# A change to a kernel

A Trainium2 kernel in raw Bass. Each change is traced through the code before it is run; then its result is given, and at the end why.

## The inputs

From the reference program:

~~~python
D_MODEL = 1024
BATCH = 1
SEQ = 1024
DEPTH = 1
CHUNK = 64
HEAD_DIM = 64
SWA_Q_HEADS = 8
SWA_KV_HEADS = 2
SWA_GROUP = SWA_Q_HEADS // SWA_KV_HEADS
SWA_WIDTH = SWA_Q_HEADS * HEAD_DIM
SWA_KV_WIDTH = SWA_KV_HEADS * HEAD_DIM
SWA_WINDOW = 128
SWA_WINDOW_CHUNKS = SWA_WINDOW // CHUNK
SB_HEADS = 8
SB_WIDTH = SB_HEADS * HEAD_DIM
SB_BLOCK = 128
ROPE_THETA = 10000.0
LN_EPS = 1e-5
DEEPNORM_ALPHA = (2.0 * DEPTH) ** 0.25
DEEPNORM_BETA = (8.0 * DEPTH) ** -0.25
COL_SIZES = (SWA_WIDTH, SWA_KV_WIDTH, SWA_KV_WIDTH, SWA_WIDTH,
             SB_WIDTH, SB_WIDTH, SB_WIDTH, SB_WIDTH,
             D_MODEL, D_MODEL)
IN_WIDTH = sum(COL_SIZES)
kernel_name = "hybrid_swa_sink_stickbreaking_gated_deepnorm"
_drawn_inputs = setup_inputs
def setup_inputs(seed: int = 0) -> dict:
    key = jax.random.key(seed)
    ks = jax.random.split(key, 9)
    f32 = jnp.float32
    x = jax.random.normal(ks[0], (BATCH, SEQ, D_MODEL), f32)
    w_in = jax.random.normal(ks[1], (DEPTH, D_MODEL, IN_WIDTH), f32) * D_MODEL ** -0.5
    b_in = 0.02 * jax.random.normal(ks[2], (DEPTH, IN_WIDTH), f32)
    sinks = 0.5 * jax.random.normal(ks[3], (DEPTH, SWA_Q_HEADS), f32)
    w_up_a = jax.random.normal(ks[4], (DEPTH, SWA_WIDTH, D_MODEL), f32) * (SWA_WIDTH ** -0.5) * DEEPNORM_BETA
    w_up_b = jax.random.normal(ks[5], (DEPTH, SB_WIDTH, D_MODEL), f32) * (SB_WIDTH ** -0.5) * DEEPNORM_BETA
    w_out = jax.random.normal(ks[6], (DEPTH, D_MODEL, D_MODEL), f32) * (D_MODEL ** -0.5) * DEEPNORM_BETA
    ln_g = 1.0 + 0.02 * jax.random.normal(ks[7], (DEPTH, D_MODEL), f32)
    ln_b = 0.02 * jax.random.normal(ks[8], (DEPTH, D_MODEL), f32)
    return {"x": x, "w_in": w_in, "b_in": b_in, "sinks": sinks, "w_up_a": w_up_a,
            "w_up_b": w_up_b, "w_out": w_out, "ln_g": ln_g, "ln_b": ln_b}
def setup_inputs(seed=0):
    import zlib
    import numpy as np
    out = dict(_drawn_inputs(seed))
    spreads = {}
    factors = {'b_in': 8.0, 'sinks': 8.0, 'w_up_a': 4.056, 'ln_g': 2.862, 'ln_b': 2.991}
    for name, (base, spread) in spreads.items():
        noise = np.random.default_rng([zlib.crc32(name.encode()), seed]).standard_normal(out[name].shape)
        drawn = base * np.exp(spread * noise) if base else spread * noise
        out[name] = __import__('jax').numpy.asarray(drawn.astype(out[name].dtype))
    for name, factor in factors.items():
        out[name] = (out[name] * factor).astype(out[name].dtype)
    return out
~~~

## The kernel

This version passes the check below. Parts that the changes do not touch are left out, as marked.

~~~python
from contextlib import ExitStack
import numpy as np
import concourse.bass as bass
from concourse import mybir
F32 = mybir.dt.float32
F32R = mybir.dt.float32r
ACT = mybir.ActivationFunctionType
ALU = mybir.AluOpType
AX_X = mybir.AxisListType.X
P = 128
SEQ = 1024
D = 1024
# ... lines 13 to 15 left out
HALF = 512
CHUNK = 64
NCHUNK = SEQ // CHUNK
# ... lines 19 to 23 left out
K_A, V_A = 0, 1
PAIR_TILES = 2
N_PAIRS = 20
UP_0 = PAIR_TILES + 2 * N_PAIRS
W_OUT = UP_0 + KT
N_TILES = W_OUT + KT
Q_PAIRS, G_PAIRS, MG_PAIR = (0, 1), (2, 3), 12
# ... lines 31 to 45 stand in the diff
def pair_kq(p):
    return 5 if p == 0 else 4 + 2 * p
def tile_of(sp, m):
    return PAIR_TILES + 2 * sp + m
def up_tile(j):
    return UP_0 + j
def whole(n):
    return n if n < PAIR_TILES else n - 2 * N_PAIRS
def raw_buffer(n):
    return n if n < PAIR_TILES else (n - UP_0) % 4
def raw_loads(n):
    return sum(raw_buffer(m) == raw_buffer(n) for m in (K_A, V_A, *range(UP_0, n + 1)) if m <= n)
# ... lines 58 to 64 stand in the diff
    j = s % 4
    return (7 - j, j + 1) if small else (j, 8 - j)
# ... lines 67 to 70 left out
def slots(s):
    at = 2 * STEP_0 + NP * s
    return (at, at + 1), (at + 2,), (at + 3, at + 4), (at + 5,), (at + 6,)
def completed(s, slot):
    return [i // 2 for i in slots(s)[slot] if i % 2]
# ... lines 76 to 89 stand in the diff
    return order
RING = ring_order()
# ... lines 92 to 96 left out
def mma3(pe, out, w_hi, w_lo, x_hi, x_lo, first, last, goes_on=False):
    pe.matmul(out, w_hi, x_hi, start=first, stop=False, skip_group_check=goes_on)
    pe.matmul(out, w_hi, x_lo, start=False, stop=False, skip_group_check=goes_on)
    return pe.matmul(out, w_lo, x_hi, start=False, stop=last, skip_group_check=goes_on)
def build(nc, xt, xn, w, bias, cos, sin, sinks, ln_g, ln_b, out):
    with ExitStack() as ctx:
        def sb(name, shape, dt=F32, where=ctx):
            return where.enter_context(nc.sbuf_tensor(name, shape, dt))
        def sem(name):
            return ctx.enter_context(nc.semaphore(name))
        def halves(t):
            return t.rearrange("p (a b) -> p a b", a=2)
        def half(h):
            return slice(HALF * h, HALF * (h + 1))
# ... lines 111 to 113 left out
        w_hi = sb("w_hi", [P, 2, D], F32R)
        w_lo = sb("w_lo", [P, 2, D], F32R)
        raw = sb("raw", [P, 2, D])
# ... lines 117 to 128 left out
        with ExitStack() as a0:
            xr = sb("xr", [P, KT, SEQ], F32, a0)
            angles = sb("angles", [P, 2, SEQ], F32, a0)
            sw = sb("sw", [P, 2, HALF], F32, a0)
            ka = sb("ka", [P, SEQ], F32, a0)
            qa01 = sb("qa01", [P, NCHUNK, 2, CHUNK], F32, a0)
        cos_t, sin_t = angles[:, 0, :], angles[:, 1, :]
# ... lines 136 to 174 left out
        def quarter(t, kh, nh):
            return t[:, 4 * kh:4 * kh + 4, half(nh)]
        op_hi = [quarter(x_hi, kh, nh) for kh, nh in ((0, 0), (1, 0), (1, 1), (0, 1))]
        op_lo = [quarter(x_lo, kh, nh) for kh, nh in ((0, 0), (1, 0), (1, 1), (0, 1))]
        op_hi += [t_ops[:, t, 0] for t in range(3)]
        op_lo += [t_ops[:, t, 1] for t in range(3)]
        def x_raw(kh, nh, i):
            return xr[:, 4 * kh + 2 * i:4 * kh + 2 * i + 2, half(nh)]
# ... lines 183 to 192 stand in the diff
        def branch(k):
            return o_t[:, k, :] if k < KT - 1 else o_b1[:]
        def ring_slot(t, q):
            return t[:, q // 2 % 2, half(q % 2)]
        def part_of(q):
            which = ORDER[q % NP]
            if which == 6:
                return w_x[:]
            m, kh = {1: (0, 0), 2: (0, 1), 3: (0, 1), 7: (0, 0), 5: (1, 0), 4: (1, 1)}[which]
            return raw[:, m, half(kh)]
# ... lines 203 to 217 left out
        x_in = [sem(f"x_in{k}") for k in range(2 * KT)]
        raw_in = [sem(f"raw_in{i}") for i in range(4)]
        a11_in, a12_in, a2_in = sem("a11_in"), sem("a12_in"), sem("a2_in")
        const_in = sem("const_in")
        first_in = [sem(f"first_in{i}") for i in range(2)]
        first_hi, first_lo = sem("first_hi"), sem("first_lo")
        rope_in, ln_in = sem("rope_in"), sem("ln_in")
        xn_in = [sem(f"xn_in{i}") for i in range(2)]
        out_done = [sem(f"out_done{i}") for i in range(2)]
        masks, eps_set, ones_set, sink_set = sem("masks"), sem("eps_set"), sem("ones_set"), sem("sink_set")
        x_hi_done, x_lo_done = sem("x_hi_done"), sem("x_lo_done")
        hi_done, lo_done = sem("hi_done"), sem("lo_done")
        half_done, v_read = sem("half_done"), sem("v_read")
        swapped, k_cos, sin_mul, rope_done = sem("swapped"), sem("k_cos"), sem("sin_mul"), sem("rope_done")
        swap_in, cos_mul = [sem(f"swap_in{b}") for b in range(4)], sem("cos_mul")
        t_raw = {t: sem(f"t_raw{t}") for t in range(1, 5)}
        t_hi = {t: sem(f"t_hi{t}") for t in range(1, 5)}
        t_lo = {t: sem(f"t_lo{t}") for t in range(1, 5)}
        part_hi, part_lo, w_sum, product_done = sem("part_hi"), sem("part_lo"), sem("w_sum"), sem("product_done")
        bank_read, block_sum, block_sig = sem("bank_read"), sem("block_sum"), sem("block_sig")
        tp_done, tp_free = sem("tp_done"), sem("tp_free")
        za_done, za_max, za_bias, za_exp, za_sum, za_p = (
            sem("za_done"), sem("za_max"), sem("za_bias"), sem("za_exp"), sem("za_sum"), sem("za_p"))
        oa_done, oa_free, oa_out = sem("oa_done"), sem("oa_free"), [sem(f"oa_out{i}") for i in range(2)]
        gate_out = [sem(f"gate_out{i}") for i in range(4)]
        z_done, keep_set, beta_set = sem("z_done"), sem("keep_set"), sem("beta_set")
        keep_cut, beta_cut, scanned, w_ready = sem("keep_cut"), sem("beta_cut"), sem("scanned"), sem("w_ready")
        turned, turned_out, o_done, o_set = sem("turned"), sem("turned_out"), sem("o_done"), sem("o_set")
        gate_sig, gate_set, ob_out = sem("gate_sig"), sem("gate_set"), sem("ob_out")
        sig_out = [sem(f"sig_out{i}") for i in range(8)]
        sig_in = [sem(f"sig_in{i}") for i in range(2)]
        o_back, gate_in, ga_sig, ga_mul, ga_set = (
            [sem(f"o_back{k}") for k in range(KT - 1)], sem("gate_in"), sem("ga_sig"), sem("ga_mul"), sem("ga_set"))
        oh_done, ol_done = sem("oh_done"), sem("ol_done")
        up_done, ya_mul, yb_mul, m_set = sem("up_done"), sem("ya_mul"), sem("yb_mul"), sem("m_set")
        mh_done, ml_done, wo_hi, wo_lo = sem("mh_done"), sem("ml_done"), sem("wo_hi"), sem("wo_lo")
        r_psum, r_set, ln_chain, ln_var, ln_std, ln_nb, ln_norm, ln_out = (
            sem("r_psum"), sem("r_set"), sem("ln_chain"), sem("ln_var"), sem("ln_std"),
            sem("ln_nb"), sem("ln_norm"), sem("ln_out"))
        ln_gain, ln_last = sem("ln_gain"), sem("ln_last")
        block = ctx.enter_context(nc.Block())
        def wait_block(eng, i, m, nh):
# ... lines 260 to 278 stand in the diff
                sp.dma_start(raw[:, 1, :], w[tile_of(i, 1)]).then_inc(a2_in, 16)
            def swap_halves(i, b):
                m, nh = BLOCKS[b]
                wait_block(sp, i, m, nh)
                if i == Q_PAIRS[0] and b == 0:
                    sp.wait_ge(t_lo[2], 2)
                    sp.wait_ge(t_lo[4], 2)
                if i == Q_PAIRS[1]:
                    sp.wait_ge(rope_done, rope_at(i - 1, b) + 1)
                for q in range(4):
                    o = 32 * (q ^ 1)
                    sp.dma_start(other_half(b)[o:o + 32, :].rearrange("p (c t) -> p c t", t=CHUNK),
                                 qa[i][32 * q:32 * q + 32, 8 * nh:8 * nh + 8, m, :]).then_inc(swap_in[b], 16)
# ... lines 292 to 296 left out
            def window_store(j):
                sp.wait_ge(oa_free, 2 * j + 2)
                sp.dma_start(o_d[0:GROUP][:, :, P * j:P * (j + 1)].rearrange("a p t -> p a t"),
                             oa_st[:, j % 2]).then_inc(oa_out[j % 2], 16)
            def merge_gate_store(i, m, nh):
                at = 4 * (i % 2) + 2 * m + nh
# ... lines 303 to 309 stand in the diff
                    sp.wait_ge(o_done, 2 * STEPS)
                    sp.wait_ge(o_set, 2 * STEPS)
                    for i in range(2):
                        sp.wait_ge(oa_out[i], 16 * NCHUNK // 4)
                    sp.wait_ge(ob_out, 16 * (PAIRS - 1))
                sp.dma_start(o_t[:, k, :], o_d[k]).then_inc(o_back[k], 16)
            def gate_back(a):
# ... lines 317 to 319 left out
                else:
                    sp.wait_ge(ga_set, a)
# ... lines 322 to 328 stand in the diff
                    sp.wait_ge(lo_done, whole(n - 4) + 1)
                else:
                    sp.wait_ge(wo_lo, n - 4 - W_OUT)
# ... lines 332 to 344 stand in the diff
                if i >= MG_PAIR and pos in (3, 6):
                    for b in {3: (0,), 6: (1, 2, 3)}[pos]:
                        merge_gate_store(i, *BLOCKS[b])
            sp.dma_start(raw[:, 0, half(0)], w[0][:, half(0)]).then_inc(first_in[0], 16)
            for h in range(2):
                for k in range(KT):
                    if h == 0 and k == 2:
                        sp.dma_start(raw[:, 0, half(1)], w[0][:, half(1)]).then_inc(raw_in[0], 16)
                    sp.dma_start(xr[:, k, half(h)], xt[k][:, half(h)]).then_inc(x_in[KT * h + k], 16)
                if h == 0:
                    sp.dma_start(raw[:, 1, half(0)], w[1][:, half(0)]).then_inc(first_in[1], 16)
                    sp.dma_start(raw[:, 1, half(1)], w[1][:, half(1)]).then_inc(raw_in[1], 16)
                    for dst, src in ((bias_c, bias), (sink_c, sinks)):
                        sp.dma_start(dst[:], src).then_inc(const_in, 16)
# ... lines 359 to 365 stand in the diff
            for c in range(NCHUNK + 4):
                if c < NCHUNK + 3:
                    after(WINDOW_1 + c)
                if c >= 5 and c % 2 == 1:
                    window_store((c - 5) // 2)
            for q in range(window_end, STEP_0):
                after(q)
            for s in range(STEPS):
                for place in range(5):
                    for q in completed(s, place):
                        after(q)
                    if s % 4 == 0 and s > 0 and place == 2:
                        p = s // 4 - 1
# ... lines 379 to 386 stand in the diff
                if q % NP == 4 and q // NP - MG_PAIR - 3 in range(GROUP):
                    output_back(q // NP - MG_PAIR - 3)
                if q % NP == 6 and q // NP - MG_PAIR - 3 in range(KT - 1 - GROUP):
                    output_back(GROUP + q // NP - MG_PAIR - 3)
                if q in (LAST_PAIR - 3, LAST_PAIR - 1):
                    load_w(UP_0 + 2 + (q - LAST_PAIR + 3) // 2)
                if q % NP == 5 and q // NP - MG_PAIR - 2 in range(1, GROUP):
# ... lines 394 to 433 left out
        def _(pool):
            pool.memset(ident[:], 0.0).then_inc(ones_set, 1)
            pool.wait_ge(ones_set, 1)
            pool.affine_select(out=ident[:], in_=ident[:], compare_op=ALU.not_equal, fill=1.0, base=0,
                               pattern=[[-1, P]], channel_multiplier=1).then_inc(masks, 1)
            def low_weights(n):
                pool.wait_ge(hi_done, whole(n) + 1)
# ... lines 441 to 450 stand in the diff
                n = min(P, P * unit(s, small)[1] - 1)
                for h in range(2):
                    pool.wait_ge(keep_set, 2 * i + h + 1)
                    kp_d = kp[:, h, 0:n]
                    pool.affine_select(out=kp_d, in_=kp_d, compare_op=ALU.is_gt, fill=1.0, base=0,
                                       pattern=[[1, n]], channel_multiplier=-1).then_inc(keep_cut, 1)
                pool.wait_ge(beta_set, i + 1)
# ... lines 458 to 475 stand in the diff
            for s in range(SB - 1):
                if s >= 2:
                    pool.wait_ge(out_done[s % 2], 32 * (s // 2))
                for h in range(2):
                    y = o_t[:, 2 + s % 2, half(h)]
                    pool.wait_ge(ln_norm, 2 * s + h + 1)
                    pool.tensor_tensor(y, o_t[:, s % 2, half(h)], g_bc[:, half(h)], ALU.mult).then_inc(ln_gain, 1)
                    pool.wait_ge(ln_gain, 2 * s + h + 1)
                    pool.tensor_tensor(y, y, b_bc[:, half(h)], ALU.add).then_inc(ln_out, 1)
        @block.scalar
        def _(act):
            def b_of(n, lo=0, hi=P):
                return bias_c[lo:hi, n:n + 1]
            def tile_used(n):
                if n < UP_0:
                    act.wait_ge(product_done, N_PRODUCTS - 2 * (UP_0 - 1 - n))
                else:
                    act.wait_ge(up_done, n - UP_0 + 1)
            def weight_hi(n):
                act.wait_ge(raw_in[raw_buffer(n)], 16 * raw_loads(n))
                tile_used(n - 2)
                act.activation(w_hi[:, ring_half(n), :], raws[raw_buffer(n)], ACT.Copy).then_inc(hi_done, 1)
            def part_high(q):
                i, which = q // NP, ORDER[q % NP]
                if which == 1:
                    act.wait_ge(a11_in, 16 * (i + 1))
                elif which == 2:
                    act.wait_ge(a12_in, 16 * (i + 1))
# ... lines 504 to 510 stand in the diff
                    act.wait_ge(product_done, q - 3)
                act.activation(ring_slot(w_hi, q), part_of(q), ACT.Copy).then_inc(part_hi, 1)
            def keys_swap(h):
                act.wait_ge(half_done, halves_done(K_A, h))
                for q in range(4):
                    o = 32 * (q ^ 1)
                    act.activation(sw[o:o + 32, h, :], ps[32 * q:32 * q + 32, 2 + h, :], ACT.Identity,
                                   bias=b_of(K_A, 32 * q, 32 * q + 32)).then_inc(swapped, 1)
# ... lines 519 to 525 left out
            def sum_hi(t):
                if t == 4:
                    act.wait_ge(half_done, 4)
                for i in range(2):
                    act.wait_ge(t_raw[t], i + 1)
                    act.activation(op_hi[SUM_OP[t]][:, 2 * i:2 * i + 2, :], x_raw(*SUM_AT[t], i),
                                   ACT.Copy).then_inc(t_hi[t], 1)
            def room(i, pos):
                m, nh = {0: (0, 0), 2: (0, 1), 4: (1, 1), 6: (1, 0)}[pos]
                if i == Q_PAIRS[1] and pos == 0:
                    act.wait_ge(t_lo[1], 2)
                    act.wait_ge(t_lo[3], 2)
                if i == G_PAIRS[0]:
                    if pos == 0:
                        act.wait_ge(t_lo[2], 2)
                    elif pos == 6:
                        act.wait_ge(rope_done, rope_at(Q_PAIRS[1], 3) + 1)
                    else:
                        act.wait_ge(rope_done, 2)
                if i == G_PAIRS[1]:
                    act.wait_ge(gate_out[GATE_SLOT[m, nh]], 16)
                for p in range(PAIRS):
                    if i == pair_kq(p) and pos == 0:
                        if p == 0:
                            act.wait_ge(rope_done, rope_at(Q_PAIRS[1], 3) + 1)
                            for m in range(2):
                                act.wait_ge(gate_out[GATE_SLOT[m, 1]], 16 * len(G_PAIRS))
                        else:
                            act.wait_ge(za_done, NCHUNK)
# ... lines 555 to 576 left out
                if i >= MG_PAIR + 2:
                    act.wait_ge(sig_out[4 * (i % 2) + 2 * m + nh], 16 * ((i - MG_PAIR) // 2))
            def read_bank(q):
# ... lines 580 to 582 left out
                if pos % 2:
                    e = 3 * i + pos // 2
                    if e >= 2:
                        act.wait_ge(block_sum, sums_after(e - 2))
                    act.activation(tmp[:, e % 2, :], bank, ACT.Copy).then_inc(bank_read, 1)
                else:
                    m, nh = {0: (0, 0), 2: (0, 1), 4: (1, 1), 6: (1, 0)}[pos]
                    room(i, pos)
                    ends = i >= MG_PAIR and pos == 6
                    act.activation(block_at(i, m, nh), like_block(i, bank), ACT.Sigmoid if ends else ACT.Identity,
# ... lines 593 to 599 stand in the diff
                act.wait_ge(gate_in, 16 * (a + 1))
# ... lines 601 to 605 left out
            def branch_hi(k):
                act.wait_ge(product_done, LAST_PAIR + k // 2 + 1)
# ... lines 608 to 611 left out
                else:
                    act.wait_ge(o_set, 2 * STEPS)
                act.activation(r_of(op_hi, k), halves(branch(k)), ACT.Copy).then_inc(oh_done, 1)
            def window_group(i):
# ... lines 616 to 626 left out
                ins.then_inc(tp_free, 1)
            def gate_b_sigmoid(p):
                i = pair_vg(p)
                for h in range(2):
                    wait_block(act, i, 1, h)
                    if p == 0 and h == 0:
                        for k in range(2):
                            act.wait_ge(oa_out[k], 16 * NCHUNK // 4)
                    if p > 0:
                        act.wait_ge(gate_set, 2 * (p - 1) + h + 1)
                    act.activation(sig_g[:, h, :], o_b[p % 2][:, half(h)], ACT.Sigmoid).then_inc(gate_sig, 1)
            def after(q):
                read_bank(q)
                split_next(q)
# ... lines 641 to 654 stand in the diff
                    for k in (2 * pos, 2 * pos + 1):
                        branch_hi(k)
                if q == N_PRODUCTS - 3:
                    weight_hi(UP_0)
# ... lines 659 to 671 left out
            sum_hi(1)
            sum_hi(3)
            part_high(0)
            part_high(1)
            sum_hi(2)
            keys_swap(1)
            value_half(1)
            part_high(2)
            sum_hi(4)
            for q in range(WINDOW_1):
                after(q)
            act.wait_ge(t_lo[2], 2)
            act.wait_ge(t_lo[4], 2)
            for c in range(NCHUNK + 3):
                if c >= 3:
                    i = c - 3
                    rows = P if i < NCHUNK - 1 else CHUNK
# ... lines 689 to 691 left out
                    act.activation(prob_t[0:rows, i % 2, :], ps[0:rows, 6, :],
                                   ACT.Copy).then_inc(tp_free, 1)
# ... lines 694 to 717 left out
            def turned_values(p):
                if p == 1:
                    act.wait_ge(gate_out[GATE_SLOT[1, 0]], 16 * len(G_PAIRS))
                for g in range(2):
                    at = RING_AT["v", p, g]
                    act.wait_ge(turned, ring_count(at, False) + 1)
                    act.activation(v_n[p % 2][:, 4 * g:4 * g + 4, :].rearrange("p a d -> p (a d)"),
                                   ps[:, 6 + at % 2, :], ACT.Copy).then_inc(turned_out, 1)
            def betas(s, small):
# ... lines 727 to 735 left out
                act.activation(bt[:, :, 0:w], z_both[:, :, 0:w], ACT.Sigmoid,
# ... lines 737 to 744 stand in the diff
                    read_bank(q)
# ... lines 746 to 748 left out
                    split_next(q)
# ... lines 750 to 760 stand in the diff
                for q in completed(s, 3):
# ... lines 762 to 765 left out
                for q in completed(s, 4):
                    after(q)
# ... lines 768 to 772 left out
            def merged_hi(k):
                act.wait_ge(m_set, 2 * k + 2)
                act.wait_ge(product_done, N_PRODUCTS)
# ... lines 776 to 802 left out
        def _(dve):
# ... lines 804 to 807 left out
            def sum_raw(t):
                for i in range(2):
                    o = x_raw(*SUM_AT[t], i)
                    if t == 1:
                        dve.wait_ge(x_lo_done, 2 * KT)
                        dve.tensor_tensor(o, x_raw(0, 1, i), o, ALU.subtract).then_inc(t_raw[t], 1)
                    elif t == 3:
                        dve.wait_ge(t_raw[1], i + 1)
                        dve.tensor_tensor(o, x_raw(1, 1, i), o, ALU.subtract).then_inc(t_raw[t], 1)
                    elif t == 2:
                        dve.wait_ge(t_raw[3], i + 1)
                        dve.tensor_tensor(o, o, x_raw(0, 0, i), ALU.subtract).then_inc(t_raw[t], 1)
                    else:
                        dve.wait_ge(t_raw[2], i + 1)
                        dve.tensor_tensor(o, o, x_raw(1, 1, i), ALU.subtract).then_inc(t_raw[t], 1)
            def sum_lo(t):
                for i in range(2):
                    dve.wait_ge(t_hi[t], i + 1)
                    at = SUM_OP[t]
                    part = slice(2 * i, 2 * i + 2)
                    dve.tensor_tensor(op_lo[at][:, part, :], x_raw(*SUM_AT[t], i), op_hi[at][:, part, :].bitcast(F32),
                                      ALU.subtract).then_inc(t_lo[t], 1)
            def rotate_keys(h):
                k_ = ka[:, half(h)]
                dve.wait_ge(swapped, 4 * (h + 1))
                dve.scalar_tensor_tensor(out=k_, in0=ps[:, 2 + h, :], scalar=bias_c[:, K_A:K_A + 1],
                                         in1=cos_t[:, half(h)], op0=ALU.add, op1=ALU.mult).then_inc(k_cos, 1)
                dve.tensor_tensor(sw[:, h, :], sw[:, h, :], sin_t[:, half(h)], ALU.mult).then_inc(sin_mul, 1)
                dve.wait_ge(k_cos, h + 1)
                dve.wait_ge(sin_mul, h + 1)
                dve.tensor_tensor(k_, k_, sw[:, h, :], ALU.add).then_inc(rope_done, 1)
            def rotate_block(i, b):
                m, nh = BLOCKS[b]
                r = rope_at(i, b)
                o, s_ = block_at(i, m, nh), other_half(b)
                dve.wait_ge(swap_in[b], 64 * (i - Q_PAIRS[0] + 1))
                dve.tensor_tensor(s_, s_, sin_t[:, half(nh)], ALU.mult).then_inc(sin_mul, 1)
                dve.tensor_tensor(o, o, like_block(i, cos_t[:, half(nh)]), ALU.mult).then_inc(cos_mul, 1)
                dve.wait_ge(sin_mul, r + 1)
# ... lines 847 to 858 stand in the diff
                if first:
                    dve.wait_ge(a2_in, 16 * (i + 1))
                    dve.wait_ge(part_lo, NP * i + 1)
                    dve.tensor_tensor(a11, a11, a21, ALU.subtract).then_inc(w_sum, 1)
# ... lines 863 to 875 stand in the diff
            def gate_b_product(p):
                for h in range(2):
                    o = o_b[p % 2][:, half(h)]
                    dve.wait_ge(gate_sig, 2 * p + h + 1)
                    dve.tensor_tensor(o, o, sig_g[:, h, :], ALU.mult).then_inc(gate_set, 1)
            def gate_a_product(a):
                dve.wait_ge(ga_sig, a + 1)
                dve.tensor_tensor(v_t[:], v_t[:], o_b0[:], ALU.mult).then_inc(ga_mul, 1)
                dve.wait_ge(o_back[a], 16)
                dve.wait_ge(ga_mul, a + 1)
                dve.tensor_tensor(o_t[:, a, :], o_t[:, a, :], v_t[:], ALU.mult).then_inc(ga_set, 1)
            def branch_lo(k):
                dve.wait_ge(oh_done, k + 1)
# ... lines 889 to 905 stand in the diff
                    for k in (2 * pos, 2 * pos + 1):
                        branch_lo(k)
            dve.memset(eps_c[:], LN_EPS).then_inc(eps_set, 1)
            first_weights_lo(0, 0)
            for h in range(2):
                for k in range(KT):
# ... lines 912 to 914 left out
                    dve.tensor_tensor(x_lo[:, k, half(h)], xr[:, k, half(h)], x_hi[:, k, half(h)].bitcast(F32),
                                      ALU.subtract).then_inc(x_lo_done, 1)
# ... lines 917 to 920 left out
            dve.tensor_scalar(nsink_c[:], sink_c[:], -1.0, None, ALU.mult).then_inc(sink_set, 1)
# ... lines 922 to 941 stand in the diff
                sm = small[:, c % 2 * 3:c % 2 * 3 + 3, :]
                dve.wait_ge(za_exp, 5 * (c + 1))
                dve.tensor_tensor(sm[:, 2, 0:4], sm[:, 2, 0:4], sm[:, 2, 4:8], ALU.add).then_inc(za_sum, 1)
# ... lines 945 to 948 left out
                dve.tensor_tensor(pr, pr, sm[:, 2, 0:4].unsqueeze(2).to_broadcast([P, 4, keys]),
                                  ALU.mult).then_inc(za_p, 1)
# ... lines 951 to 992 left out
            def gated_out(s, small):
# ... lines 994 to 999 left out
                dve.tensor_tensor(o, o, ps[:, 6 + RING_AT["o", i, 0] % 2, 0:P], ALU.mult).then_inc(o_set, 1)
            for q in range(window_end, STEP_0):
                after(q)
            for s in range(STEPS):
                break_sticks(s, False)
                if s > 0:
                    gated_out(s - 1, True)
# ... lines 1007 to 1022 stand in the diff
            gated_out(STEPS - 1, True)
            for q in range(STEP_0 + NP * STEPS // 2 + 2, N_PRODUCTS):
                after(q)
            def merge(j):
# ... lines 1027 to 1029 left out
                for h in range(2):
                    sig_a, sig_b = sig_m[:, 4 * (j % 2) + h, :], sig_m[:, 4 * (j % 2) + 2 + h, :]
                    dve.tensor_tensor(sig_a, sig_a, ps[:, banks[h], :], ALU.mult).then_inc(ya_mul, 1)
                    dve.tensor_tensor(sig_b, sig_b, ps[:, banks[2 + h], :], ALU.mult).then_inc(yb_mul, 1)
                    dve.wait_ge(ya_mul, 2 * j + h + 1)
                    dve.wait_ge(yb_mul, 2 * j + h + 1)
                    dve.tensor_tensor(o_t[:, j, half(h)], sig_a, sig_b, ALU.add).then_inc(m_set, 1)
# ... lines 1037 to 1098 left out
        def _(pe):
# ... lines 1100 to 1120 left out
            def half_product(u):
                q, part = u // 2, u % 2
                which = ORDER[q % NP]
                if part == 0:
                    pe.wait_ge(part_lo, q + 1)
                    if q < 2:
# ... lines 1127 to 1138 stand in the diff
                                k == 0 and not goes_on, k == 3, goes_on)
                if part:
# ... lines 1141 to 1144 left out
            def t_bank(i):
                if i >= 4:
                    pe.wait_ge(tp_free, i)
                    return ps[:, 6, :]
                if i >= 2:
                    pe.wait_ge(tp_free, i - 1)
# ... lines 1151 to 1169 left out
            for c in range(NCHUNK + 4):
# ... lines 1171 to 1178 left out
                    last.then_inc(tp_done, 1)
                if c < NCHUNK + 3:
                    product(WINDOW_1 + c)
                if c < NCHUNK:
                    if c == 0:
                        pe.wait_ge(rope_done, rope_at(Q_PAIRS[1], 3) + 1)
                    if c >= 2:
                        pe.wait_ge(za_exp, 5 * (c - 1))
                    keys = P if c < NCHUNK - 1 else CHUNK
                    for pr in range(2):
# ... lines 1189 to 1193 left out
                if c >= 4:
                    i = c - 4
                    pe.wait_ge(tp_free, 4 + i + 1)
                    if i >= 1:
                        pe.wait_ge(oa_free, i)
# ... lines 1199 to 1213 left out
            def turn_values(p):
                wait_block(pe, pair_vg(p), 0, 1)
                for g in range(2):
                    bank = ring_bank(("v", p, g))
                    for b_ in range(4 * g, 4 * g + 4):
                        last = pe.transpose(bank[:, P * (b_ % 4):P * (b_ % 4) + P], v_t[:, P * b_:P * (b_ + 1)],
                                            ident[:])
                    last.then_inc(turned, 1)
            def scores(s, small):
                i, p = 2 * s + small, s // 4
                tb, nb = unit(s, small)
                if i > 0:
                    pe.wait_ge(beta_set, i)
                if s % 4 == 0 and not small:
                    wait_block(pe, pair_kq(p), 1, 1)
                    wait_block(pe, pair_kq(p), 1, 0)
                for at in range(0, P * nb, HALF):
                    m = min(HALF, P * nb - at)
                    for h in range(2):
                        r = slice(HD * h, HD * h + HD)
# ... lines 1234 to 1261 left out
            def fill(s, place):
                for u in slots(s)[place]:
                    if u > 2 * STEP_0:
# ... lines 1265 to 1274 stand in the diff
                fill(s, 0)
                if s > 0:
                    turn(s - 1, True, (0, 1))
                fill(s, 1)
# ... lines 1279 to 1287 stand in the diff
                fill(s, 4)
                values(s, False)
            last_unit = STEP_0 + NP * STEPS // 2
            product(last_unit)
            turn(STEPS - 1, True, (0, 1))
# ... lines 1293 to 1357 left out
def columns():
# ... lines 1359 to 1363 left out
    order = {K_A: k_a + tile, V_A: v_a + tile}
# ... lines 1365 to 1392 left out
    half = HD // 2
# ... lines 1394 to 1411 left out
~~~

## The check

Each version is built for the chip and then run in the instruction-level simulator with its race detector on. The run must end, and the outputs must be finite and agree with the reference within bounds. A version can fail by a data race, a semaphore race, a deadlock, NaN or inf, wrong values, a read of memory that it has not written, or a refusal by the build. The simulator fills memory that was never written with NaN and refuses most reads of bytes that still belong to an earlier tile. The race detector takes semaphore waits and drains, with what follows from them, as order. Queue order serves between TensorE's matmuls and transposes, except in the row-tile case below; on another engine it does not order a compute instruction's write after an earlier compute instruction's read, whatever the distance. It also counts as data races, when nothing orders them, two engines on one PSUM bank and 32-partition quadrant, reads included; two matmuls from different row tiles of one tiling mode into one bank and quadrant; and two Pool instructions in which different Q7 cores both read or both write the same 16 partitions, the cores being counted from each operand's start partition. A wait on an engine's compute instruction covers its earlier compute instructions. Most reads of SBUF or PSUM bytes last written under another tensor's name are refused, padding included.

## Change 1, to the kernel above

~~~diff
--- before.py
+++ after.py
@@ -31,15 +31,15 @@
 WARM_UP = 24
 BETWEEN = 16
 STEPS = 4 * PAIRS
-ORDER = (1, 2, 6, 3, 7, 5, 4)
+ORDER = (1, 2, 6, 5, 7, 3, 4)
 NP = len(ORDER)
 OPERAND = {1: 0, 2: 1, 3: 2, 4: 3, 5: 4, 6: 5, 7: 6}
 N_PRODUCTS = NP * N_PAIRS
-WINDOW_0, WINDOW_1 = 14, 18
+WINDOW_1 = 21
 STEP_0 = 42
 LAST_PAIR = NP * (N_PAIRS - 1)
 UP_BANKS = ((2, 3, 4, 5), (6, 7, 0, 1))
-BLOCKS = ((0, 0), (0, 1), (1, 1), (1, 0))
+BLOCKS = ((0, 0), (1, 1), (0, 1), (1, 0))
 GATE_SLOT = {(0, 0): 0, (1, 0): 1, (0, 1): 2, (1, 1): 3}
 def pair_vg(p):
     return 4 if p == 0 else 5 + 2 * p
@@ -58,7 +58,7 @@
 def ring_half(n):
     return n % 2
 def sums_after(e):
-    return 4 * (e // 3) + (1, 2, 4)[e % 3]
+    return e + 1
 def halves_done(n, h):
     return 2 * h + n + 1
 def unit(s, small):
@@ -76,14 +76,14 @@
 def next_parts(q):
     return {0: (q + 3, q + 4), 5: (), 6: (q + 3,)}.get(q % NP, (q + 4,)) if q < N_PRODUCTS - 4 else ()
 def ring_order():
-    order = [("v", 0, g) for g in range(2)]
+    order = []
     for s in range(STEPS + 1):
         if s > 0:
             order += [("t", 2 * (s - 1) + 1, g) for g in range(unit_banks(s - 1, True))]
             order += [("o", 2 * (s - 1) + 1, 0)]
         if s == STEPS:
             break
-        if s % 4 == 0 and s > 0:
+        if s % 4 == 0:
             order += [("v", s // 4, g) for g in range(2)]
         order += [("t", 2 * s, g) for g in range(unit_banks(s, False))]
         order += [("o", 2 * s, 0)]
@@ -183,10 +183,10 @@
         SUM_AT = {1: (0, 0), 2: (1, 1), 3: (0, 1), 4: (1, 0)}
         SUM_OP = {1: OPERAND[5], 2: OPERAND[6], 3: OPERAND[7], 4: OPERAND[4]}
         def r_of(t, k):
-            return t[(0, 1, 5, 2)[k // 2]][:, 2 * (k % 2):2 * (k % 2) + 2, :]
+            return t[(0, 1, 5, 4)[k // 2]][:, 2 * (k % 2):2 * (k % 2) + 2, :]
         def m_of(k, lo):
             if k < 6:
-                return (op_lo if lo else op_hi)[(6, 4, 3)[k // 2]][:, 2 * (k % 2):2 * (k % 2) + 2, :]
+                return (op_lo if lo else op_hi)[(6, 2, 3)[k // 2]][:, 2 * (k % 2):2 * (k % 2) + 2, :]
             return (m_6 if k == 6 else m_7)[:, lo]
         def other_half(b):
             return prob[:, b, :] if b < 3 else prob_t[:, 0, :]
@@ -260,19 +260,17 @@
             if (m, nh) == (1, 0):
                 eng.wait_ge(bank_read, NP * i + 7)
             else:
-                eng.wait_ge(block_sum, 4 * i + {(0, 0): 1, (0, 1): 3, (1, 1): 4}[m, nh])
+                eng.wait_ge(block_sum, 3 * i + BLOCKS.index((m, nh)) + 1)
         def rope_at(i, b):
             return 2 + 4 * i + b
         window_end = WINDOW_1 + NCHUNK + 3
         @block.sync
         def _(sp):
-            def load_a1(i):
+            def load_a1(i, kh):
                 if i > 0:
-                    sp.wait_ge(part_lo, NP * (i - 1) + 4)
-                sp.dma_start(raw[:, 0, half(1)], w[tile_of(i, 0)][:, half(1)]).then_inc(a12_in, 16)
-                if i > 0:
-                    sp.wait_ge(part_lo, NP * (i - 1) + 5)
-                sp.dma_start(raw[:, 0, half(0)], w[tile_of(i, 0)][:, half(0)]).then_inc(a11_in, 16)
+                    sp.wait_ge(part_lo, NP * (i - 1) + 5 + kh)
+                sp.dma_start(raw[:, 0, half(kh)],
+                             w[tile_of(i, 0)][:, half(kh)]).then_inc(a12_in if kh else a11_in, 16)
             def load_a2(i):
                 if i > 0:
                     sp.wait_ge(part_lo, NP * (i - 1) + 7)
@@ -303,7 +301,7 @@
                 if (m, nh) == (1, 0):
                     sp.wait_ge(bank_read, NP * i + 7)
                 else:
-                    sp.wait_ge(block_sig, 3 * (i - MG_PAIR) + {(0, 0): 1, (0, 1): 2, (1, 1): 3}[m, nh])
+                    sp.wait_ge(block_sig, 3 * (i - MG_PAIR) + BLOCKS.index((m, nh)) + 1)
                 sp.dma_start(sig_d[i - MG_PAIR, m][:, half(nh)], sig_m[:, at, :]).then_inc(sig_out[at], 16)
             def output_back(k):
                 if k == 0:
@@ -322,7 +320,7 @@
                 sp.dma_start(v_t[:], gate_d[a]).then_inc(gate_in, 16)
             def load_w(n):
                 if n < UP_0 + 2:
-                    sp.wait_ge(part_lo, LAST_PAIR + (5, 7)[n - UP_0])
+                    sp.wait_ge(part_lo, LAST_PAIR + 6 + n - UP_0)
                 elif n < UP_0 + 4:
                     sp.wait_ge(o_done, 2 * STEPS)
                 elif n <= W_OUT + 4:
@@ -332,13 +330,12 @@
                 sp.dma_start(raws[raw_buffer(n)], w[n]).then_inc(raw_in[raw_buffer(n)], 16)
             def after(q):
                 i, pos = q // NP, q % NP
-                if pos == 0 and i + 1 < N_PAIRS:
-                    load_a1(i + 1)
+                if pos < 2 and i + 1 < N_PAIRS:
+                    load_a1(i + 1, pos)
                 if pos == 2 and i + 1 < N_PAIRS:
                     load_a2(i + 1)
-                if i in Q_PAIRS and pos in (1, 5, 6):
-                    for b in {1: (0,), 5: (1, 2), 6: (3,)}[pos]:
-                        swap_halves(i, b)
+                if i in Q_PAIRS and pos in (1, 4, 5, 6):
+                    swap_halves(i, (1, 4, 5, 6).index(pos))
                 if i in G_PAIRS and pos in (2, 6):
                     for b in {2: (0,), 6: (1, 2, 3)}[pos]:
                         gate_store(i, *BLOCKS[b])
@@ -359,7 +356,8 @@
             sp.dma_start(cos_t, cos).then_inc(rope_in, 16)
             sp.dma_start(sin_t, sin).then_inc(rope_in, 16)
             sp.wait_ge(lo_done, 2)
-            load_a1(0)
+            load_a1(0, 0)
+            load_a1(0, 1)
             load_a2(0)
             for q in range(WINDOW_1):
                 after(q)
@@ -379,8 +377,8 @@
                         sp.wait_ge(o_set, 8 * (p + 1))
                         sp.dma_start(o_d[4 + p], o_b[p % 2][:]).then_inc(ob_out, 16)
             for q in range(STEP_0 + NP * STEPS // 2, N_PRODUCTS):
-                if q in (LAST_PAIR, LAST_PAIR + 2):
-                    load_w(UP_0 + (q - LAST_PAIR) // 2)
+                if q in (LAST_PAIR + 1, LAST_PAIR + 2):
+                    load_w(UP_0 + q - LAST_PAIR - 1)
                 after(q)
                 if q == STEP_0 + NP * STEPS // 2 + 2:
                     gate_back(0)
@@ -441,10 +439,6 @@
                 at = ring_half(n)
                 pool.tensor_tensor(w_lo[:, at, :], raws[raw_buffer(n)], w_hi[:, at, :].bitcast(F32),
                                    ALU.subtract).then_inc(lo_done, 1)
-            def low_part(q):
-                pool.wait_ge(part_hi, q + 1)
-                pool.tensor_tensor(ring_slot(w_lo, q), part_of(q), ring_slot(w_hi, q).bitcast(F32),
-                                   ALU.subtract).then_inc(part_lo, 1)
             def cut_causal(s, small):
                 i = 2 * s + small
                 kp, bt = (keep_small, beta_small) if small else (keep_big, beta_big)
@@ -458,18 +452,9 @@
                 bt_d = bt[:, :, 0:P]
                 pool.affine_select(out=bt_d, in_=bt_d, compare_op=ALU.is_gt, fill=0.0, base=0,
                                    pattern=[[0, 2], [1, P]], channel_multiplier=-1).then_inc(beta_cut, 1)
-            for q in range(3):
-                low_part(q)
-            for q in range(STEP_0):
-                for n in next_parts(q):
-                    low_part(n)
             for s in range(STEPS):
                 cut_causal(s, False)
                 cut_causal(s, True)
-            pool.wait_ge(part_lo, next_parts(STEP_0 + NP * STEPS // 2)[0])
-            for q in range(STEP_0 + NP * STEPS // 2, N_PRODUCTS):
-                for n in next_parts(q):
-                    low_part(n)
             for n in range(UP_0, W_OUT + 1):
                 low_weights(n)
             pool.wait_ge(ln_in, 32)
@@ -504,7 +489,7 @@
                 elif which == 4:
                     act.wait_ge(a2_in, 16 * (i + 1))
                 else:
-                    act.wait_ge(w_sum, 4 * i + {7: 1, 6: 2, 3: 3, 5: 4}[which])
+                    act.wait_ge(w_sum, 4 * i + {7: 1, 6: 2, 5: 3, 3: 4}[which])
                 if q < 4:
                     act.wait_ge(half_done, (3, 3, 4, 4)[q])
                 else:
@@ -593,7 +578,7 @@
                                    bias=b_of(tile_of(i, m))).then_inc(bank_read, 1)
             def block_sigmoid(i, b):
                 m, nh = BLOCKS[b]
-                act.wait_ge(block_sum, 4 * i + (1, 3, 4)[b])
+                act.wait_ge(block_sum, 3 * i + b + 1)
                 o = block_at(i, m, nh)
                 act.activation(o, o, ACT.Sigmoid).then_inc(block_sig, 1)
             def gate_a_sigmoid(a):
@@ -641,14 +626,12 @@
             def split_next(q):
                 i, pos = q // NP, q % NP
                 if i >= MG_PAIR:
-                    for b in {2: (0,), 6: (1, 2)}.get(pos, ()):
+                    for b in {2: (0,), 5: (1,), 6: (2,)}.get(pos, ()):
                         block_sigmoid(i, b)
-                if WINDOW_0 > q >= NP + 2 and q - NP - 2 < 4:
+                if NP + 2 <= q < NP + 6:
                     window_group(q - NP - 2)
                 for n in next_parts(q):
                     part_high(n)
-                if q == STEP_0 - 2:
-                    gate_b_sigmoid(0)
                 if pos == 3 and i - MG_PAIR - 3 in range(GROUP):
                     gate_a_sigmoid(i - MG_PAIR - 3)
                 if i == N_PAIRS - 1 and pos < 4:
@@ -737,8 +720,6 @@
                                scale=SCALE).then_inc(beta_set, 1)
             for q in range(window_end, STEP_0):
                 after(q)
-                if q == STEP_0 - 4:
-                    turned_values(0)
             for s in range(STEPS):
                 betas(s, False)
                 for q in completed(s, 0):
@@ -750,11 +731,12 @@
                 for q in completed(s, 1):
                     after(q)
                 betas(s, True)
-                if s % 4 == 0 and s > 0:
+                if s % 4 == 0:
                     gate_b_sigmoid(s // 4)
-                    turned_values(s // 4)
                 for q in completed(s, 2):
                     read_bank(q)
+                if s % 4 == 0:
+                    turned_values(s // 4)
                 turned_blocks(s, False, (0, 1))
                 for q in completed(s, 2):
                     split_next(q)
@@ -847,12 +829,10 @@
                 dve.wait_ge(cos_mul, r - 1)
                 dve.tensor_tensor(o, o, like_block(i, s_), ALU.add).then_inc(rope_done, 1)
             def add_block(i, k):
-                m, nh = ((0, 0), (0, 1), (0, 1), (1, 1))[k]
-                e = 3 * i + (0, 1, 2, 2)[k]
+                m, nh = BLOCKS[k]
+                e = 3 * i + k
                 o = block_at(i, m, nh)
-                dve.wait_ge(bank_read, NP * i + (2, 4, 6, 6)[k])
-                if k == 2:
-                    dve.wait_ge(block_sum, 4 * i + 2)
+                dve.wait_ge(bank_read, NP * i + (2, 5, 6)[k])
                 dve.tensor_tensor(o, o, like_block(i, tmp[:, e % 2, :]), ALU.add).then_inc(block_sum, 1)
             def weight_sums(i, first):
                 a11, a12, a21, a22 = (raw[:, m, half(kh)] for m in range(2) for kh in range(2))
@@ -863,13 +843,11 @@
                     dve.wait_ge(w_sum, 4 * i + 1)
                     dve.tensor_tensor(w_x[:], a22, a11, ALU.subtract).then_inc(w_sum, 1)
                 else:
+                    dve.wait_ge(w_sum, 4 * i + 2)
+                    dve.tensor_tensor(a21, a21, a22, ALU.add).then_inc(w_sum, 1)
                     dve.wait_ge(part_lo, NP * i + 2)
-                    dve.wait_ge(w_sum, 4 * i + 2)
                     dve.tensor_tensor(a12, a12, w_x[:], ALU.subtract).then_inc(w_sum, 1)
-                    dve.tensor_tensor(a21, a21, a22, ALU.add).then_inc(w_sum, 1)
             def low_part(q):
-                if q == next_parts(STEP_0)[0]:
-                    dve.wait_ge(part_lo, q)
                 dve.wait_ge(part_hi, q + 1)
                 dve.tensor_tensor(ring_slot(w_lo, q), part_of(q), ring_slot(w_hi, q).bitcast(F32),
                                   ALU.subtract).then_inc(part_lo, 1)
@@ -889,17 +867,19 @@
                 dve.tensor_tensor(r_of(op_lo, k), halves(branch(k)), r_of(op_hi, k).bitcast(F32),
                                   ALU.subtract).then_inc(ol_done, 1)
             def after(q):
+                sums(q)
+                for n in next_parts(q):
+                    low_part(n)
+            def sums(q):
                 i, pos = q // NP, q % NP
-                if i - 1 in Q_PAIRS and pos < 3:
-                    rotate_block(i - 1, pos + 1)
-                for k in {1: (0,), 3: (1,), 5: (2, 3)}.get(pos, ()):
+                if i - 1 in Q_PAIRS and pos in (0, 2):
+                    rotate_block(i - 1, 2 + pos // 2)
+                for k in {1: (0,), 4: (1,), 5: (2,)}.get(pos, ()):
                     add_block(i, k)
                 if pos in (4, 5) and i + 1 < N_PAIRS:
                     weight_sums(i + 1, pos == 4)
-                if i in Q_PAIRS and pos == 3:
-                    rotate_block(i, 0)
-                if q == STEP_0 - 1:
-                    gate_b_product(0)
+                if i in Q_PAIRS and pos in (3, 6):
+                    rotate_block(i, pos // 3 - 1)
                 if pos == 4 and i - MG_PAIR - 3 in range(GROUP):
                     gate_a_product(i - MG_PAIR - 3)
                 if i == N_PAIRS - 1 and pos < 4:
@@ -922,20 +902,24 @@
             sum_raw(1)
             sum_raw(3)
             sum_raw(2)
-            sum_raw(4)
+            low_part(0)
+            low_part(1)
             weight_sums(0, True)
             sum_lo(2)
+            low_part(2)
             weight_sums(0, False)
-            sum_lo(3)
             sum_lo(1)
             after(0)
+            sum_raw(4)
+            sum_lo(3)
             after(1)
+            after(2)
             sum_lo(4)
             dve.wait_ge(rope_in, 32)
             rotate_keys(0)
-            after(2)
+            after(3)
             rotate_keys(1)
-            for q in range(3, WINDOW_1):
+            for q in range(4, WINDOW_1):
                 after(q)
             def prob_norm(c):
                 keys = P if c < NCHUNK - 1 else CHUNK
@@ -1007,16 +991,12 @@
                 for place in range(2):
                     for q in completed(s, place):
                         after(q)
-                        for n in next_parts(q):
-                            low_part(n)
                 break_sticks(s, True)
-                if s % 4 == 0 and s > 0:
+                if s % 4 == 0:
                     gate_b_product(s // 4)
                 for place in range(2, 5):
                     for q in completed(s, place):
                         after(q)
-                        for n in next_parts(q):
-                            low_part(n)
                 gated_out(s, False)
             after(STEP_0 + NP * STEPS // 2)
             after(STEP_0 + NP * STEPS // 2 + 1)
@@ -1127,12 +1107,12 @@
                         pe.wait_ge(v_read, q + 1)
                     else:
                         pe.wait_ge(bank_read, q - 1)
-                t = {6: 2, 3: None, 7: 3, 5: 1, 4: 4}.get(which)
+                t = {6: 2, 5: 1, 7: 3, 4: 4}.get(which)
                 if q < NP and t:
                     pe.wait_ge(t_lo[t], part + 1)
                 x_h, x_l = op_hi[OPERAND[which]], op_lo[OPERAND[which]]
                 w_h, w_l = ring_slot(w_hi, q), ring_slot(w_lo, q)
-                goes_on = which in (6, 7, 4)
+                goes_on = which in (6, 7, 4, 3)
                 for k in range(2 * part, 2 * part + 2):
                     wk = slice(P * k, P * (k + 1))
                     last = mma3(pe, ps[:, q % 2, :], w_h[:, wk], w_l[:, wk], x_h[:, k, :], x_l[:, k, :],
@@ -1265,10 +1245,8 @@
                         half_product(u)
             for q in range(window_end, STEP_0):
                 product(q)
-                if q == STEP_0 - 4:
-                    pe.wait_ge(oa_free, NCHUNK)
-                    pe.wait_ge(tp_free, 4 + NCHUNK)
-                    turn_values(0)
+            pe.wait_ge(oa_free, NCHUNK)
+            pe.wait_ge(tp_free, 4 + NCHUNK)
             half_product(2 * STEP_0)
             for s in range(STEPS):
                 scores(s, False)
@@ -1279,9 +1257,9 @@
                 if s > 0:
                     values(s - 1, True)
                 scores(s, True)
-                if s % 4 == 0 and s > 0:
+                fill(s, 2)
+                if s % 4 == 0:
                     turn_values(s // 4)
-                fill(s, 2)
                 turn(s, False, (0, 1))
                 fill(s, 3)
                 turn(s, False, (2, 3))
~~~

### Trace

1. The diff, hunk by hunk.
 - ORDER becomes (1,2,6,5,7,3,4); WINDOW_0 is dropped; WINDOW_1 goes from 18 to 21; BLOCKS is reordered.
 - sums_after(e) becomes e+1, so block_sum counts 3 per pair.
 - ring_order: the "v" entries of pair 0 move into s=0.
 - r_of and m_of: operand indices 2 and 4 trade places.
 - wait_block, merge_gate_store and block_sigmoid use 3 per pair.
 - load_a1 is split by kh, with part_lo +5 and +6; load_w waits change.
 - swap_halves, rotate_block and add_block change positions.
 - Pool's low_part is removed and DVE does all parts.
 - part_high's w_sum map is {7:1,6:2,5:3,3:4}.
 - gate_b_sigmoid(0), turned_values(0) and turn_values(0) move into s=0.
 - The DVE start-up is reordered; goes_on gains product 3.

2. The products. Positions are 0:1, 1:2, 2:6, 3:5, 4:7, 5:3, 6:4. Bank q%2 on odd NP would alternate between pairs, so the accumulation must be read from goes_on and read_bank. The old positions were 1,2,6,3,7,5,4 with goes_on for 6,7,4. Product q with q%2 as bank: q=0 in bank 0, q=1 in bank 1, q=2 (6) on bank 0 continuing product 1, q=4 (7) on bank 0, q=6 (4) on bank 0. New: 3 at pos 5 goes on in bank 1 after 2 (pos 1) and 5 (pos 3). Winograd form: U1=p1+p6; block (0,0)=p1+p2; U2=U1+p7; (1,1)=U2+p5 (old order: p3 gave (0,1)=U1+p5'+p3). Old bank-1 reads: pos 1=p2, pos 3=p3, pos 5=p5, with blocks k0 (0,0)+=p2, k1 (0,1)+=p3, k2 (0,1)+=p5, k3 (1,1)+=p5. Identity bases were pos 0 (0,0), pos 2 (0,1)=U1, pos 4 (1,1)=U2, pos 6 (1,0)=U2+p4.

3. New: (0,1)=U1+p5+p3, where bank 1 at pos 5 holds p5+p3, and (1,1)=U2+p5, from the tmp copy at pos 3. Thus k1 (1,1) adds tmp of pos 3 (e=3i+1), and k2 (0,1) adds tmp of pos 5 (e=3i+2). The arithmetic is the same. Base (1,1) is read at pos 4, so bank_read NP*i+5; (0,1) is based at pos 2 and tmp read at pos 5, bank_read +6. The wait tuple (2,5,6) agrees, and after positions {1,4,5} agree.

4. tmp slot reuse: read_bank waits block_sum sums_after(e-2)=e-1. Sum order is e, one each, so add e-2 done means count e-1. Closed.

5. PSUM accumulation across pairs. For odd i, q=7 is bank 1; p2 is bank 0; parity flips consistently, since 6, 7, 4 share parity with pos 0, and 3 and 5 with pos 1. Start flag: pos 3 (5) starts fresh with goes_on False, overwriting p2; pos 5 continues. Does the product wait for the bank's last read? `pe.wait_ge(bank_read, q - 1)` means reads 0..q-2 are done. ACT reading the partial bank before more accumulation is ordered. Product 5 with half_product likewise. Closed.

6. Weight operands. part_of: 3 → (0,1)=a12, 5 → (1,0)=a21. Sums: S for 7 is a11-a21; 6 is w_x=a22-a11'; 5 is a21+a22 (w_sum 3); 3 is a12-w_x (w_sum 4). Map {7:1,6:2,5:3,3:4} matches the new issue order.
 - a12 is overwritten after part_lo NP*i+2 (parts 1 and 2 split), and w_sum +2 covers w_x. ACT's read of a12 precedes part_lo. Closed.
 - a21 += a22 waits w_sum 4i+2, which covers the earlier read of a21 in a11-a21. Product 4's part reads a22, which is not changed.
 - w_x is rewritten for pair i+1 at pos 4. It was last read by `a12 - w_x` (w_sum 4i+4) and part 6's split (part_lo NP*i+3). The next pair waits part_lo NP*(i+1)+1 and w_sum 4(i+1)+1, both DVE increments after those. Covered.

7. The loads. load_a1(i,0) overwrites a11, read by part 7 (pos 4), so part_lo NP*(i-1)+5. load_a1(i,1) overwrites a12, read by part 3 (pos 5), +6. load_a2 covers pos 6, +7; its a21 reader is pos 3. The readers of w_sum and ACT are implied by part_lo. load_w(UP_0) needs raw buffer 0 = raw[:,0]: +6 after pos 5; buffer 1 = +7. Exact.

8. Timing of next_parts: q%NP=0 → q+3 and q+4; 5 → none; 6 → q+3; otherwise q+4. So after(0) splits 3 and 4; after(1) 5; 2 → 6; 3 → 7; 4 → 8; 6 → 9. Part 7 (next pair, pos 0) is split at after(3) and needs a11 of pair i+1, loaded after part_lo NP*i+5. DVE's low_part for pos 4 is at after(0), so it is available. Part 8 needs a12_in, whose load needs part_lo +6, at after(1). weight_sums(i+1,True) at pos 4 needs a2_in, loaded after part_lo +7, at after(2), and part_lo NP*(i+1)+1, the part split in after(3). The second sums at pos 5 need part_lo NP*(i+1)+2: split in after(4) on DVE, after sums(4). Then part 9 (6), in after(6), needs w_sum 2. Parts 10, 11 (5, 7) are in after(7), following weight_sums at pos 5. No cycle in steady state.

9. Ring slots. ring_slot t[:, q//2%2, half(q%2)] gives 4 slots. part_high(q) waits product_done q-3, so product q-4 is done. Part 4 in after(0) waits product 0. DVE's w_lo overwrite follows part_hi. At the start, ring slots hold w_hi of K and V tiles; `half_done, (3,3,4,4)[q]` guards q<4.

10. Start-up. DVE runs low_part(0), (1), needing ACT part_high(0), (1), after sum_hi(1), sum_hi(3). part_high(0) waits half_done 3. ACT sum_hi(1), sum_hi(3) wait t_raw[1], t_raw[3], issued. Are the DVE actions feeding half_done 3 before low_part(0)? They belong to x_lo and the weights, before sum_raw. ACT then does sum_hi(2) (t_raw[2], issued), keys_swap(1), value_half(1), waiting half_done for h=1: K gives 3, V gives 4. half_done 4 needs only PE. part_high(2) needs w_sum 2.

11. Does w_sum 2 arrive? weight_sums(0,True): a2_in, part_lo 1, then the first sum and w_x, giving w_sum 2. Before low_part(2), sum_lo(2) needs t_hi[2], issued by ACT before part_high(2). DVE low_part(2) needs part_hi 3, from ACT part_high(2), needing w_sum 2. Fine. weight_sums(0,False): part_lo 2, w_sum 2. sum_lo(1) needs t_hi[1]. after(0): no sums at pos 0, then low_part(3), low_part(4).

12. Can low_part(3) wait on ACT, while ACT waits on DVE sum_raw(4)? ACT's order is part_high(2), `sum_hi(4)`, then after(0), which issues part_high(3). sum_hi(4) contains `act.wait_ge(t_raw[4], i + 1)` for i=0,1. t_raw[4] is incremented only in DVE sum_raw(4).
 - The new DVE order is low_part(2), weight_sums(0,False), sum_lo(1), `after(0)`, `sum_raw(4)`.
 - after(0) calls low_part(3), which does `dve.wait_ge(part_hi, 4)`.
 - part_hi reaches only 3 from part_high(0), (1), (2). The fourth comes from ACT after(0) → split_next(0) → next_parts(0)=(3,4), behind sum_hi(4) in ACT's stream.

13. Is the ACT start-up sequence printed in full around this? The printed lines are sum_hi(1), sum_hi(3), part_high(0), part_high(1), sum_hi(2), keys_swap(1), value_half(1), part_high(2), sum_hi(4), `for q in range(WINDOW_1): after(q)`. They are context with no diff lines. No part_high(3) comes before sum_hi(4). Could another engine raise part_hi or t_raw[4]? part_hi is incremented only in part_high on ACT; t_raw[t] only in sum_raw on DVE.

14. Does DVE's after(0) really include the low part at q=0? `def after(q): sums(q); for n in next_parts(q): low_part(n)`, and next_parts(0) = (3, 4), since q < N_PRODUCTS-4 = 136. The dict entry for 0 is `(q + 3, q + 4)`. So DVE waits for part_hi ≥ 4, ACT waits for t_raw[4] ≥ 1, each behind the other. In the old code after(0) on DVE had no low part in this range, and sum_raw(4) stood earlier, so no cycle existed.

15. Remaining places, briefly. rotate_block order: b0 at pos 3, b1 at pos 6, b2 and b3 at next pos 0 and 2; rope_at follows that order. The r_of and m_of swaps put branch operands in index 4 (product 5, last at pos 3) instead of 2 (product 3, now pos 5), consistent with the new order. Neither precedes the start-up stall.

16. Forecast: the start-up cycle is certain on every schedule, since both queues are in order and no third party raises either semaphore. ACT stops at sum_hi(4), DVE at low_part(3), PE soon after at product 3, and the run should hang before any output is produced. No race evident in the printed lines comes earlier.

Verdict before the run: it deadlocks (chance of passing: 3 in 100).

### Result

The version deadlocked.

~~~text
DeadlockException: Deadlock detected!
simulate(): machine quiescent with 19 timeline(s) still parked — deadlock:
  core 0 I-2554: parked on SemWait { wait: SyncWait { sync_type: semaphore, id: 165, ant_name: Some("part_hi"), wait_mode: sem_ge_imm, wait_value: Some(4), wait_reg: None }, receive_overhead_ns: 7 }
  core 0 I-4247: parked on SemWait { wait: SyncWait { sync_type: semaphore, id: 169, ant_name: Some("bank_read"), wait_mode: sem_ge_imm, wait_value: Some(1), wait_reg: None }, receive_overhead_ns: 12 }
  core 0 I-489: parked on SemWait { wait: SyncWait { sync_type: semaphore, id: 189, ant_name: Some("keep_set"), wait_mode: sem_ge_imm, wait_value: Some(1), wait_reg: None }, receive_overhead_ns: 8 }
  core 0 I-81: parked on SemWait { wait: SyncWait { sync_type: semaphore, id: 166, ant_name: Some("part_lo"), wait_mode: sem_ge_imm, wait_value: Some(5), wait_reg: None }, receive_overhead_ns: 0 }
[cut]
~~~

## Trying a fix

Step 12 found it: the parked `part_hi` 4 is DVE's `low_part(3)`, ahead of `sum_raw(4)`, for which ACT's `sum_hi(4)` waits. `sum_raw(4)` must precede `after(0)`. Likewise `after(3)` precedes `rotate_keys(1)`: `rotate_block(0, 0)` waits for `sin_mul` 3, but only 2 can arrive.

~~~diff
--- before.py
+++ after.py
@@ -910,6 +910,6 @@
             weight_sums(0, False)
             sum_lo(1)
+            sum_raw(4)
             after(0)
-            sum_raw(4)
             sum_lo(3)
             after(1)
@@ -918,6 +918,6 @@
             dve.wait_ge(rope_in, 32)
             rotate_keys(0)
+            rotate_keys(1)
             after(3)
-            rotate_keys(1)
             for q in range(4, WINDOW_1):
                 after(q)
~~~

`sum_raw(4)` needs only `t_raw[2]`, already issued, so ACT passes `sum_hi(4)` and issues part 3. `rotate_keys(1)` needs `swapped` 8, which ACT raises before `after(0)`; then `sin_mul` reaches 3 in `rotate_block(0, 0)`. No slot or semaphore total changes. The risk is a fault hidden behind the start-up, in left-out code of the window or of the steps; the printed counts agree. Chance of passing: 80 in 100.

The patched version failed with a data race.

~~~text
RaceCondition: Single-core race (core 0)
READ(ks0) without proper synchronization with prior op WRITE(ks0) which is DVE instruction #268, but this READ is only synchronized with DVE instructions through #267.
Prior Instruction I-3024 : DVE TensorTensor wait:S[bank_read]>=41 out=[dt.float32@ks0_set+512:[[1024, 128], [1, 512]]] in=[dt.float32@ks0_set+512:[[1024, 128], [1, 512]], dt.float32@tmp_set+512:[[1024, 128], [1, 512]]] op=AluOpType.add  update:S[block_sum]++1
Current Instruction I-5084 :  PE Matmult out=[dt.float32@ps_set+1536:[[4096, 128], [1, 512]]] in=[dt.float32@ks0_set+512:[[1024, 64], [1, 512]], dt.float32@qs0_set:[[1024, 64], [1, 128]]] start_tensor_calc=True stop_tensor_calc=True tile_size=(64, 128) tile_position=(0, 0) 
~~~

### A second try, on top of the first

The first fault is gone; another, hidden behind it, shows. In the message DVE's instruction waits for `bank_read` 41 = 7·5 + 6: `add_block(5, 2)`, which writes block (0, 1) into `ks0` from column 512. PE's matmul from `scores` reads that half, ordered only after DVE instruction 267, not 268. `scores` calls `wait_block(pe, pair_kq(p), 1, 1)`. Before change 1, (1, 1) was the last sum, count 4·i + 4, and covered (0, 1). The new `BLOCKS` makes (1, 1) second: 3·5 + 2 = 17, while (0, 1) is third, 18. A repair has to wait for the third sum. `wait_block` with (0, 1) does so and still covers the two earlier sums; (1, 0) keeps its own wait. The printed `gate_b_sigmoid` names the blocks it reads, and `turn_values`, which reads (0, 0) and (0, 1), waits for (0, 1), now the last sum, which covers (0, 0) too.

~~~diff
--- before.py
+++ after.py
@@ -1206,5 +1206,5 @@
                     pe.wait_ge(beta_set, i)
                 if s % 4 == 0 and not small:
-                    wait_block(pe, pair_kq(p), 1, 1)
+                    wait_block(pe, pair_kq(p), 0, 1)
                     wait_block(pe, pair_kq(p), 1, 0)
                 for at in range(0, P * nb, HALF):
~~~

Waiting for `block_sum` 3·i + 3 orders `scores` after all three DVE sums of the pair, and the kept (1, 0) wait after ACT's base. DVE reaches these sums before the step needs them: pair 5 ends at product 41, and pair 10 at 76, before step 12 at 84. No deadlock should follow. A left-out line that relied on (1, 1) being last could still race. Chance of passing: 77 in 100.

The patched version passed the check.

The passing run confirms the waits together; the patched version was not run on a chip. The new `scores` wait cures the race, and step 0 reads all eight key blocks, so it adds no needless order. The placements of `sum_raw(4)` after `after(0)` and `rotate_keys(1)` after `after(3)` are given up; the latter was not tested alone. The first try's "the printed counts agree" is false: `scores` waited for 17, not 18. Its `swapped` 8 rests on left-out lines.

## Why change 1 failed

The deciding rule of the deadlock is in-order issue on both engines. The Trainium skill's PSUM page calls the ScalarE and VectorE queues strict FIFO, so a chip would hang too; not run there. Before the change `sum_raw(4)` stood ahead of `after(0)`, and Pool took the low parts, so DVE waited for no part in `after(0)`.

`rotate_block(0, 0)` shows the same rule within one queue: an engine cannot pass a wait whose increment stands later in its own stream. `rotate_keys(1)` used to stand before `after(3)` in DVE's stream.

The race has another rule. A wait for a count covers the increments up to it and nothing later, so a wait on one block's sum covers the other blocks' sums only while that block is summed last. In `scores` the old order gave that. On a chip, too, only a semaphore orders PE after DVE.

The trace in hindsight. The deadlock was reached: steps 12 to 14 hold, and the first message confirms the DVE wait.

Step 16 is false in "PE soon after at product 3". The product wait is `pe.wait_ge(bank_read, q - 1)`, and the message shows value 1, so q = 2. That read is the first in ACT's `after(0)`, so PE stops at product 2.

Step 7's "raw buffer 0 = raw[:,0]" and step 10's "value_half(1), waiting half_done" rest on left-out definitions. Neither decides the result.

Step 15 checked the places of `rotate_block` but not the start-up call of `rotate_keys(1)`, which the diff leaves behind `after(3)`. Steps 1 and 3 took in the new counts and order of the blocks, yet no step went on to `scores`, whose unchanged line waits for (1, 1). The first stop hid both. The steady state of steps 3 to 9 was reached only in the patched versions, the last of which passed.

To carry over. When splitting work moves from one engine into another engine's per-product routine, walk both start-up queues in order and check that no new wait stands ahead of an increment which the partner needs before it can answer that wait. When counted increments change their order, check each wait against all the data read behind it, and not only against the block that it names.
